# A change to a kernel

A Trainium2 kernel in raw Bass. Each change is traced through the code before it is run; then its result is given, and at the end why.

## The inputs

From the reference program:

~~~python
D_MODEL = 1024
BATCH = 1
SEQ = 1024
DEPTH = 1
ATT_HEADS = 4
ATT_QK_DIM = D_MODEL // 16
ATT_V_DIM = 2 * ATT_QK_DIM
ATT_WIDTH = ATT_HEADS * ATT_V_DIM
Q_COLS = ATT_HEADS * 2 * ATT_QK_DIM
Q_BLOCK = 128
LRU_WIDTH = D_MODEL // 4
LRU_BLOCKS = 4
LRU_BLOCK_DIM = LRU_WIDTH // LRU_BLOCKS
LRU_CONV = 4
LRU_C = 8.0
CONV_WIDTH = D_MODEL // 4
CONV_KERNEL = 31
COL_WIDTHS = (Q_COLS, Q_COLS, ATT_WIDTH, LRU_WIDTH, LRU_WIDTH, CONV_WIDTH, CONV_WIDTH)
IN_COLS = sum(COL_WIDTHS)
SPLIT_POINTS = tuple(sum(COL_WIDTHS[:i + 1]) for i in range(len(COL_WIDTHS) - 1))
V_START = 2 * Q_COLS
V_END = V_START + ATT_WIDTH
D_MIX = ATT_WIDTH + LRU_WIDTH + CONV_WIDTH
N_EXPERTS = 32
TOP_K = 4
D_EXPERT = D_MODEL
SWIGLU_LIMIT = 7.0
SWIGLU_ALPHA = 1.702
MOE_BLOCK = 128
LN_EPS = 1e-5
kernel_name = "hymba_style_diffattn_rglru_conformer_moe_deepnorm"
~~~

The reference program's inputs, by name, type and shape:

~~~text
x: float32 [1, 1024, 1024]
ln_in_g: float32 [1024]
ln_in_b: float32 [1024]
w_in: float32 [1, 1024, 2560]
lam_q1: float32 [1, 64]
lam_k1: float32 [1, 64]
lam_q2: float32 [1, 64]
lam_k2: float32 [1, 64]
subln_g: float32 [1, 128]
lru_conv_w: float32 [1, 4, 256]
lru_conv_b: float32 [1, 256]
lru_wa: float32 [1, 4, 64, 64]
lru_ba: float32 [1, 256]
lru_wx: float32 [1, 4, 64, 64]
lru_bx: float32 [1, 256]
lru_lambda: float32 [1, 256]
cf_conv_w: float32 [1, 31, 256]
cf_conv_b: float32 [1, 256]
cf_ln_g: float32 [1, 256]
cf_ln_b: float32 [1, 256]
w_out: float32 [1, 1024, 1024]
ln1_g: float32 [1, 1024]
ln1_b: float32 [1, 1024]
router_w: float32 [1, 1024, 32]
router_b: float32 [1, 32]
moe_w1: float32 [1, 32, 1024, 2048]
moe_b1: float32 [1, 32, 2048]
moe_w2: float32 [1, 32, 1024, 1024]
moe_b2: float32 [1, 32, 1024]
ln2_g: float32 [1, 1024]
ln2_b: float32 [1, 1024]
~~~

## The kernel

This version passes the check below. Parts that the changes do not touch are left out, as marked.

~~~python
import math
from contextlib import ExitStack
import concourse.bass as bass
from concourse import mybir
F32 = mybir.dt.float32
F32R = mybir.dt.float32r
F16 = mybir.dt.float16
BF16 = mybir.dt.bfloat16
I32 = mybir.dt.int32
U32 = mybir.dt.uint32
ALU = mybir.AluOpType
ACT = mybir.ActivationFunctionType
AX = mybir.AxisListType
P = 128
D = 1024
S = 1024
KT = D // P
TT = S // P
HALF = 512
EPS = 1e-5
ALPHA = 2.0 ** 0.25
HEADS = 4
DK = D // 16
# ... lines 24 to 28 left out
GROUP = D // 4
CT = GROUP // P
LRU_TAPS, CF_TAPS = 4, 31
LRU_C = 8.0
EXPERTS = 32
TOP_K = 4
LIMIT = 7.0
SWIGLU_ALPHA = 1.702
CAP = 256
# ... lines 38 to 44 stand in the diff
TILES = (1, 2)
BIG = 1 << 20
IN_PIECES = ["cf_a", "cf_b", "lru_x", "lru_y", "v0", "v1", "q0", "q1", "k0", "k1"]
IN_COLUMN = {"q0": 0, "q1": 256, "k0": 512, "k1": 768, "v0": 1024, "v1": 1280,
             "lru_x": 1536, "lru_y": 1792, "cf_a": 2048, "cf_b": 2304}
FRONT_SLOTS = 4
# ... lines 51 to 60 stand in the diff
    jobs += [(("mean", h), "dve") for h in range(2)]
    jobs += [(("v", t), "act") for t in (4, 5)]
    jobs += [(("gate", 0, w, h), "act") for w in ("a", "x") for h in range(2)]
    jobs += [(("v", t), "act") for t in (6, 7)]
    jobs += [(("var", h), "act") for h in range(2)]
    jobs += [(("in", "q0", c, h), "act") for c in range(CT) for h in range(2)]
    jobs += [(("gate", 1, w, h), "act") for w in ("a", "x") for h in range(2)]
    jobs += [(("in", p, c, h), "act") for p in ("q1", "k0", "k1") for c in range(CT) for h in range(2)]
    units = [(h, q) for h in range(HEADS) for q in range(TT)]
    for u, (h, q) in enumerate(units):
        jobs += [(("pT", h, q, g), "act") for g in range(q // 4 + 1)]
        if u:
            jobs += [(("o",) + units[u - 1], "dve")]
    jobs += [(("o",) + units[-1], "dve")]
    jobs += [(("oT", h, g), "act") for h in range(HEADS) for g in range(2)]
    for t in range(TT + 1):
        if t < TT:
            jobs += [(("mix", t, c), "dve") for c in range(2)]
        if t:
            jobs += [(("h1T", t - 1, g), "act") for g in range(2)] + [(("logit", t - 1), "dve")]
    jobs += [("rank", "dve")]
    return jobs
def hybrid_layer(nc, x, ln_in_g, ln_in_b, w_in, lam_q1, lam_k1, lam_q2, lam_k2, subln_g,
                 lru_conv_w, lru_conv_b, lru_wa, lru_ba, lru_wx, lru_bx, lru_lambda,
                 cf_conv_w, cf_conv_b, cf_ln_g, cf_ln_b, w_out, ln1_g, ln1_b,
                 router_w, router_b, moe_w1, moe_b1, moe_w2, moe_b2, ln2_g, ln2_b, out):
# ... lines 87 to 89 left out
    for engine in ("act", "dve"):
# ... lines 91 to 94 left out
    h1_rows = nc.dram_tensor("h1_rows", [S, D], F32).ap()
    b1_parts = nc.dram_tensor("b1_parts", [EXPERTS, 2, 2 * D], F32).ap()
    b2_parts = nc.dram_tensor("b2_parts", [EXPERTS, 2, D], F32).ap()
# ... lines 98 to 100 left out
    h1_tiles = h1_rows.rearrange("(t p) d -> p t d", p=P)
# ... lines 102 to 106 left out
    with ctx:
# ... lines 108 to 112 left out
        def sem(name):
            return ctx.enter_context(nc.semaphore(name))
        ring = sb("ring", [P, PIECES, KT * PIECE])
        h_res = sb("h_res", [P, TT, D])
        big = sb("big", [P, KT, S])
        scr = sb("scr", [P, 4, S])
        cfb = sb("cfb", [P, CT, S])
        lrx = sb("lrx", [P, CT, S])
        def slot(s):
            return ring[:, s, :].rearrange("p (k n) -> p k n", k=KT)
        x_in = ring[:, 6:10, :].rearrange("p s (t d) -> p (s t) d", d=D)
        b1_rows = ring[0:EXPERTS, 10, :]
        b2_rows = ring[0:EXPERTS, 11, D:2 * D]
        chan_rows = ring[0:CHAN_ROWS, 11, 0:GROUP]
        dpar_rows = ring[0:2 * KT + 1, 11, GROUP:GROUP + P]
        lam_in = ring[:, 11, HALF:HALF + 4 * DK].rearrange("p (a n) -> p a n", a=4)
        qT = ring[:, 6:8, :].rearrange("p s (h t) -> p (s h) t", h=2)
        kT = ring[:, 8:10, :].rearrange("p s (h t) -> p (s h) t", h=2)
        v = ring[:, 10:12, :].rearrange("p s (t n) -> p (s t) n", n=HALF)
        lry = ring[:, 4, :].rearrange("p (i s) -> p i s", i=CT)
        cfa = ring[:, 5, :].rearrange("p (i s) -> p i s", i=CT)
        pT = ring[:, 5, :].rearrange("p (b k q) -> p b k q", b=2, k=TT)
        hT = big
# ... lines 136 to 138 left out
        xc, ga, gx, mul = (scr[:, i, :] for i in range(4))
        alibi = scr[:, 2, :]
        h1T = big[:, 4, :].rearrange("p (k q) -> p k q", k=KT)
# ... lines 142 to 147 left out
        def alias(name, base, base_name, first, shape):
            row = 4 * math.prod(base.shape[2:])
            return nc.alloc_sbuf_tensor_at(name, shape, F32R, offset=at[base_name] + first * row)
        high = alias("high", ring, "ring", 4, [P, SPLIT, HK, HALF])
        low = alias("low", ring, "ring", 8, [P, SPLIT, HK, HALF])
# ... lines 153 to 162 stand in the diff
        lin = scr[:, 3, :].rearrange("p (t n) -> p t n", t=2)
        pick = scr[:, 2, :].bitcast(F16).rearrange("p (t s) -> p t s", t=TT)
        y_got = big[:, :, :].rearrange("p (b k) s -> p b k s", b=2)
        ident = sb("ident", [P, P])
        eps_t = sb("eps_t", [P, 1])
        pad = sb("pad", [P, 16])
        chan_mean = sb("chan_mean", [P, P])
        before = sb("before", [P, P], BF16)
        ones = sb("ones", [P, P], BF16)
        chan = sb("chan", [P, CT, CHAN_ROWS])
        dpar = sb("dpar", [P, 2 * KT + 1])
        ones_r = sb("ones_r", [P, P], F32R)
        gate_w = sb("gate_w", [P, 2, CT, P])
        router = sb("router", [P, KT, EXPERTS])
        router_bias = sb("router_bias", [P, EXPERTS])
        lam_s = sb("lam_s", [P, 8])
        soft = sb("soft", [P, 6, CT])
        decay = sb("decay", [P, 2, CT])
# ... lines 181 to 221 left out
        iota_g = sb("iota_g", [P, TABLE])
        iota_s = sb("iota_s", [P, CAP], F16)
        token_at = sb("token_at", [P, 2], I32)
        ps = ctx.enter_context(nc.psum_tensor("ps", [P, 8, HALF], F32))
# ... lines 226 to 231 stand in the diff
        w_loaded = [sem(f"w_loaded{i}") for i in range(FRONT_SLOTS)]
        raw_loaded = [sem(f"raw_loaded{i}") for i in range(RAW)]
        norm_loaded = [sem(f"norm_loaded{i}") for i in range(3)]
        const_ready = sem("const_ready")
# ... lines 236 to 257 left out
        soft_s = sem("soft_s")
        lam_s1 = sem("lam_s1")
# ... lines 260 to 274 left out
        h1_stored = sem("h1_stored")
# ... lines 276 to 278 left out
        alpha_ready = sem("alpha_ready")
# ... lines 280 to 287 left out
        high_ready = sem("high_ready")
        low_by_dve = sem("low_by_dve")
        low_by_pool = sem("low_by_pool")
# ... lines 291 to 302 left out
        b1_high = sem("b1_high")
# ... lines 304 to 306 left out
        ones_r_ready = sem("ones_r_ready")
# ... lines 308 to 315 left out
        def by_tiles(eng, left, body):
            with eng.If(left < P + 1):
                body(TILES[0])
            with eng.Else():
                body(TILES[1])
# ... lines 321 to 341 stand in the diff
            eng.wait_ge(job_full, NUMBER[name] + 1)
        def was_read(eng, name):
            eng.wait_ge(read_by[READER[name]], ORDINAL[name] + 1)
        @block.sync
        def _(sp):
            def w_in_piece(i):
                name = IN_PIECES[i]
                if i >= FRONT_SLOTS:
                    full(sp, LAST_USE[IN_PIECES[i - FRONT_SLOTS]])
                c = IN_COLUMN[name]
                sp.dma_start(slot(i % FRONT_SLOTS), w_in_v[:, :, c:c + PIECE]).then_inc(w_loaded[i % FRONT_SLOTS], 16)
            for i in range(4):
                sp.dma_start(x_in[:, 2 * i:2 * i + 2, :], x_tiles[:, 2 * i:2 * i + 2, :]).then_inc(x_loaded[i], 16)
            for i in range(len(IN_PIECES)):
                w_in_piece(i)
                if i == 1:
                    sp.dma_start(norm_rows[:, 0, :], ln_in_g.partition_broadcast(P)).then_inc(norm_loaded[0], 16)
                    sp.dma_start(norm_rows[:, 1, :], ln_in_b.partition_broadcast(P)).then_inc(norm_loaded[0], 16)
            for i in range(4):
                last = max(n for n in range(len(IN_PIECES)) if n % FRONT_SLOTS == i)
                full(sp, LAST_USE[IN_PIECES[last]])
                sp.dma_start(slot(i), w_out_v[:, :, i * PIECE:(i + 1) * PIECE]).then_inc(w_loaded[i], 16)
            full(sp, ("o",) + UNITS[-1])
            sp.wait_ge(score_read, 2 * len(UNITS))
            sp.dma_start(norm_rows[:, 0, :], ln1_g[0].partition_broadcast(P)).then_inc(norm_loaded[1], 16)
            sp.dma_start(norm_rows[:, 1, :], ln1_b[0].partition_broadcast(P)).then_inc(norm_loaded[1], 16)
            def expert_piece(e, n):
                p = n % PIECES
                if p < 8:
                    c, kh = (p // 2 % 2) * D + (p // 4) * HALF, p % 2
                    src = w1_v[e, :, HK * kh:HK * (kh + 1), c:c + HALF]
                else:
                    c, kh = (p % 2) * HALF, (p - 8) // 2
# ... lines 375 to 400 stand in the diff
            sp.wait_ge(out_stored, 16 * TT)
            sp.wait_ge(h1_stored, 16 * TT)
        @block.gpsimd
        def _(pool):
# ... lines 405 to 409 left out
            step(nc.gpsimd.memset(ident[:, :], 0.0))
            nc.gpsimd.affine_select(out=ident[:, :], in_=ident[:, :], compare_op=ALU.not_equal, fill=1.0,
                                    base=0, pattern=[[-1, P]], channel_multiplier=1).then_inc(const_ready, 1)
            step(nc.gpsimd.memset(gate_w[:, :, :, :], 0.0))
            for w, src in enumerate((lru_wa, lru_wx)):
                for i in range(CT):
                    for b in range(2):
                        pool.dma_start(gate_w[64 * b:64 * b + 64, w, i, 64 * b:64 * b + 64],
                                       src[0, 2 * i + b]).then_inc(gate_w_loaded, 16)
            nc.gpsimd.memset(chan_mean[:, :], 1.0 / GROUP)
            nc.gpsimd.memset(ones_t[:, :], 1.0)
            step(nc.gpsimd.memset(ones[:, :], 1.0))
            nc.gpsimd.affine_select(out=before[:, :], in_=ones[:, :], compare_op=ALU.is_gt, fill=0.0,
# ... lines 423 to 429 left out
            nc.gpsimd.iota(token_no[:, :], pattern=[[P, TT]], base=0, channel_multiplier=1,
                           allow_small_or_imprecise_dtypes=True).then_inc(const_ready, 1)
            pool.wait_ge(b1_high, 1)
            nc.gpsimd.tensor_tensor(b1_split[1], b1_rows, b1_split[0].bitcast(F32), ALU.subtract)
            nc.gpsimd.tensor_tensor(b2_split[1], b2_rows, b2_split[0].bitcast(F32), ALU.subtract).then_inc(b1_low, 1)
            pool.wait_ge(norm_loaded[0], 32)
            full(pool, ("hT", 1, KT - 1))
            for t in range(TT):
                step(nc.gpsimd.tensor_tensor(h_res[:, t, :], h_res[:, t, :], norm_rows[:, 0, :], ALU.mult))
                nc.gpsimd.tensor_tensor(h_res[:, t, :], h_res[:, t, :], norm_rows[:, 1, :],
                                        ALU.add).then_inc(h_rows_ready, 1)
# ... lines 441 to 461 left out
            pool.wait_ge(h1_stored, 16 * TT)
# ... lines 463 to 472 left out
            total = pool.value_load(ends_i[0:1, EXPERTS - 1:EXPERTS], min_val=EXPERTS, max_val=MAX_BLOCKS)
            with pool.Fori(0, total) as g:
# ... lines 475 to 487 left out
                pool.wait_ge(piece_done, g * PIECES + 7)
# ... lines 489 to 494 left out
            pool.wait_ge(xT_read, total * 2 + 2)
            pool.wait_ge(x_got, total * 32 + 32)
            pool.wait_ge(bias_loaded[0], total * 16 + 16)
            pool.wait_ge(y_stored, total * 32 + 32)
# ... lines 499 to 507 left out
        @block.scalar
        def _(act):
            n = [0]
            def step(ins):
# ... lines 512 to 526 stand in the diff
            for dst, src in loads:
                act.dma_start(dst, src).then_inc(params_loaded, 16)
            def finish(ins, name):
                ins.then_inc(read_by["act"], 1)
            act.wait_ge(eps_ready, 1)
            for hf in range(2):
                act.wait_ge(mean_ready, hf + 1)
                nc.scalar.activation(std[:, 4 * hf:4 * hf + 4], mv[:, 4 * hf:4 * hf + 4, 1], ACT.Sqrt,
                                     bias=eps_t[:, 0:1]).then_inc(std_ready, 1)
                act.wait_ge(norm_ready, hf + 1)
# ... lines 537 to 544 stand in the diff
            step(nc.scalar.mul(gain_o[:, :], dpar[:, 2 * KT:2 * KT + 1], 1.0 - LAM_INIT))
            def hT_read(hf, k):
# ... lines 547 to 565 stand in the diff
                full(act, name)
                if p == "cf_a":
                    finish(nc.scalar.copy(cfa[:, c, cols], bank(name)), name)
                elif p == "cf_b":
                    finish(nc.scalar.activation(cfb[:, c, cols], bank(name), ACT.Sigmoid), name)
                elif p == "lru_x":
                    finish(nc.scalar.copy(lrx[:, c, cols], bank(name)), name)
                elif p == "lru_y":
                    finish(nc.scalar.activation(lry[:, c, cols], bank(name), ACT.Gelu_apprx_tanh), name)
                else:
                    dst = qT if p[0] == "q" else kT
                    if (p, c, h) == ("q0", 0, 0):
                        act.wait_ge(b1_stored, 64)
                    finish(nc.scalar.copy(dst[:, 2 * int(p[1]) + c, cols], bank(name)), name)
            def v_read(t):
                full(act, ("v", t))
                finish(nc.scalar.copy(v[:, t, :], bank(("v", t))), None)
            def gate_read(i):
                for w, dst, row in (("a", ga, ROW_BA), ("x", gx, ROW_BX)):
                    for h in range(2):
                        full(act, ("gate", i, w, h))
                        if i and w == "a" and not h:
                            act.wait_ge(lru_ready, i)
                        finish(nc.scalar.activation(dst[:, h * HALF:(h + 1) * HALF], bank(("gate", i, w, h)),
                                                    ACT.Sigmoid, bias=chan[:, i, row:row + 1]), None)
# ... lines 591 to 593 left out
                step(nc.scalar.activation(mul, ga, ACT.Exp, scale=decay[:, 1, i:i + 1]))
                nc.scalar.activation(ga, ga, ACT.Exp, scale=decay[:, 0, i:i + 1]).then_inc(decays, 1)
                act.wait_ge(one_minus, i + 1)
                nc.scalar.activation(mul, mul, ACT.Sqrt).then_inc(root, 1)
            for p in ("cf_a", "cf_b"):
                for c in range(CT):
# ... lines 600 to 605 stand in the diff
            for p in ("lru_x", "lru_y"):
                for c in range(CT):
                    for h in range(2):
                        in_read(p, c, h)
            act.wait_ge(b1_low, 1)
            for i in range(2):
                act.dma_start(b1_parts[:, i, :], b1_split[i].bitcast(F32)).then_inc(b1_stored, 16)
                act.dma_start(b2_parts[:, i, :], b2_split[i].bitcast(F32)).then_inc(b1_stored, 16)
# ... lines 614 to 616 left out
            for h in range(2):
                was_read(act, ("mean", h))
                nc.scalar.activation(cfa[:, :, h * HALF:(h + 1) * HALF], cfb[:, :, h * HALF:(h + 1) * HALF],
# ... lines 620 to 622 left out
            for h in range(2):
                if not h:
                    full(act, ("var", 1))
                finish(nc.scalar.activation(cfa[:, 0, h * HALF:(h + 1) * HALF], bank(("var", h)), ACT.Sqrt,
                                            bias=eps_t[:, 0:1]), None)
            for c in range(CT):
# ... lines 629 to 632 left out
            for i in range(CT):
                nc.scalar.activation(cfb[:, i, :], cfb[:, i, :], ACT.Silu, bias=chan[:, i, ROW_CF_BETA:ROW_CF_BETA + 1],
                                     scale=chan[:, i, ROW_CF_G:ROW_CF_G + 1]).then_inc(cf_ready, 1)
            for p in ("q1", "k0", "k1"):
                for c in range(CT):
                    for h in range(2):
                        in_read(p, c, h)
            def exps(u):
                h, q = UNITS[u]
                act.wait_ge(top_ready, u + 1)
                for c in range(2):
                    m = maps[:, u % 2, c, 0:(q + 1) * P]
                    nc.scalar.activation(m, m, ACT.Exp, bias=ntop[:, u % 2, c:c + 1], scale=SCALE,
                                         accum_out=mass[:, u % 2, c:c + 1]).then_inc(exp_ready, 1)
            def map_read(u):
                h, q = UNITS[u]
                for g in range(q // 4 + 1):
                    k = min(4, q + 1 - 4 * g)
                    full(act, ("pT", h, q, g))
                    finish(nc.scalar.copy(pT[:, u % 2, 4 * g:4 * g + k, :],
                                          bank(("pT", h, q, g))[:, 0:k * P].rearrange("p (k q) -> p k q", q=P)), None)
# ... lines 654 to 660 left out
            for h in range(HEADS):
                for g in range(2):
                    full(act, ("oT", h, g))
                    finish(nc.scalar.activation(oT[:, h, g * HALF:(g + 1) * HALF], bank(("oT", h, g)), ACT.Copy,
                                                scale=gain_o[:, 0:1]), None)
            def h1T_read(t):
                for g in range(2):
                    full(act, ("h1T", t, g))
                    finish(nc.scalar.copy(h1T[:, 4 * g:4 * g + 4, :],
                                          bank(("h1T", t, g)).rearrange("p (k q) -> p k q", q=P)), None)
            for t in range(TT):
# ... lines 672 to 675 left out
                act.wait_ge(mix_norm, t + 1)
                nc.scalar.activation(h_res[:, t, :], h_res[:, t, :], ACT.Identity, bias=shift[:, t:t + 1],
                                     scale=inv[:, t:t + 1]).then_inc(mix_normed, 1)
            h1T_read(TT - 1)
            def split_high(g, n):
# ... lines 681 to 704 stand in the diff
                left = act.value_load(left_i[0:1, bass.ds(g, 1)], min_val=-BIG, max_val=BIG)
                row = act.value_load(row_i[0:1, bass.ds(g, 1)], min_val=0, max_val=S * TOP_K)
                def body(tiles):
                    def sigmoid(c):
                        act.wait_ge(hidden_read, g * 4 + (2 * c + 1))
# ... lines 710 to 713 left out
                    def aT_read_high(c):
                        act.wait_ge(aT_full, g * 2 + (c + 1))
                        dst = act_high[:, HK * c:HK * (c + 1), 0:tiles * P].rearrange("p k (t n) -> p t k n", n=P)
                        src = ps[:, 4 + 2 * c:4 + 2 * c + tiles, :].rearrange("p t (k n) -> p t k n", n=P)
                        nc.scalar.copy(dst, src).then_inc(aT_high_ready, 1)
                    def y_take(c):
                        act.wait_ge(piece_done, g * PIECES + (11 + c))
                        nc.scalar.copy(y_out[:, 0:tiles, c * HALF:(c + 1) * HALF],
                                       ps[:, 2 * c:2 * c + tiles, :]).then_inc(y_read, 1)
                    split_high(g, 4)
                    split_high(g, 5)
                    sigmoid(0)
                    split_high(g, 6)
                    split_high(g, 7)
                    split_high(g, 8)
                    split_high(g, 9)
                    aT_read_high(0)
                    sigmoid(1)
                    split_high(g, 10)
                    split_high(g, 11)
                    for th in range(2):
                        xT_read_high(g + 1, th)
                    split_high(g, 12)
                    aT_read_high(1)
                    split_high(g, 13)
                    act.wait_ge(y_stored, g * 32 + 32)
                    y_take(0)
                    split_high(g, 14)
                    y_take(1)
                    split_high(g, 15)
                    act.wait_ge(y_read, g * 2 + 4)
                    if tiles > 1:
                        act.dma_start(y_rows[bass.ds(row + P, P), :], y_out[:, 1, :]).then_inc(y_stored, 16)
                    else:
                        act.sem_inc(y_stored, 16)
# ... lines 749 to 754 stand in the diff
                nc.scalar.activation(h_res[:, t, :], h_res[:, t, :], ACT.Identity, bias=shift[:, t:t + 1],
                                     scale=inv[:, t:t + 1]).then_inc(fin_normed, 1)
        @block.vector
        def _(dve):
# ... lines 759 to 768 left out
            def finish(ins):
                ins.then_inc(read_by["dve"], 1)
            V.memset(eps_t[:, :], EPS).then_inc(eps_ready, 1)
            def row_stats(src, t):
                for c in range(2):
                    mark(V.bn_stats(stats[:, t % 2, 6 * c:6 * c + 6], src[:, c * HALF:(c + 1) * HALF]))
# ... lines 775 to 779 left out
            for hf in range(2):
                for t in range(4 * hf, 4 * hf + 4):
                    dve.wait_ge(x_loaded[t // 2], 16)
                    last = row_stats(x_in[:, t, :], t)
                    if t % 4 < 3:
                        mark(last)
                    else:
                        last.then_inc(mean_ready, 1)
# ... lines 788 to 793 stand in the diff
                                             scale=1.0, scalar=0.0, op0=ALU.mult, op1=ALU.add,
                                             accum_out=lam_s[:, i:i + 1])
                if i:
# ... lines 797 to 803 stand in the diff
            V.tensor_tensor(soft[:, 0, :], lam_c, soft[:, 4, :], ALU.min).then_inc(soft_s, 1)
            dve.wait_ge(soft_s, 2)
            V.tensor_scalar(soft[:, 2, :], soft[:, 1, :], 1.0, None, ALU.add).then_inc(soft_s, 1)
            dve.wait_ge(soft_s, 4)
            step(V.tensor_scalar(soft[:, 5, :], soft[:, 2, :], -1.0, 1e-30, ALU.add, ALU.max))
            step(V.reciprocal(soft[:, 5, :], soft[:, 5, :]))
            step(V.tensor_tensor(soft[:, 5, :], soft[:, 5, :], soft[:, 3, :], ALU.mult))
            step(V.scalar_tensor_tensor(soft[:, 2, :], soft[:, 2, :], 1.0, soft[:, 5, :], ALU.is_equal, ALU.add))
            step(V.tensor_tensor(soft[:, 2, :], soft[:, 2, :], soft[:, 1, :], ALU.mult))
            step(V.scalar_tensor_tensor(soft[:, 2, :], soft[:, 4, :], 0.0, soft[:, 2, :], ALU.max, ALU.add))
            V.tensor_scalar(decay[:, 0, :], soft[:, 2, :], -LRU_C, None, ALU.mult)
            V.tensor_scalar(decay[:, 1, :], soft[:, 2, :], -2.0 * LRU_C, None, ALU.mult).then_inc(decay_ready, 1)
            dve.wait_ge(lam_s1, 2)
# ... lines 817 to 829 stand in the diff
            settle()
            def tap(out_t, in_t, i, row, back, first_bias=None):
                w = chan[:, i, row:row + 1]
                if first_bias is not None:
                    return V.tensor_scalar(out_t, in_t, w, chan[:, i, first_bias:first_bias + 1], ALU.mult, ALU.add)
                return V.scalar_tensor_tensor(out_t[:, back:], in_t[:, :S - back], w, out_t[:, back:], ALU.mult, ALU.add)
            for j in range(CF_TAPS):
                for i in range(CT):
# ... lines 838 to 850 left out
            def lru(i):
                dve.wait_ge(decays, i + 1)
                step(V.tensor_scalar(mul, mul, -1.0, 1.0, ALU.mult, ALU.add))
                V.tensor_scalar(mul, mul, 1e-30, None, ALU.max).then_inc(one_minus, 1)
                step(V.tensor_tensor(gx, gx, xc, ALU.mult))
                dve.wait_ge(root, i + 1)
                step(V.tensor_tensor(gx, gx, mul, ALU.mult))
                step(V.tensor_tensor_scan(lrx[:, i, :], ga, gx, 0.0, ALU.mult, ALU.add))
                V.tensor_tensor(lrx[:, i, :], lrx[:, i, :], lry[:, i, :], ALU.mult).then_inc(lru_ready, 1)
            was_read(dve, ("in", "lru_y", 1, 1))
            dve.wait_ge(h_rows_ready, TT)
            lru_conv(0)
            for h in range(2):
                full(dve, ("mean", h))
                cols = slice(h * HALF, (h + 1) * HALF)
                mark(V.tensor_tensor(cfb[:, 0, cols], cfb[:, 0, cols], bank(("mean", h)), ALU.subtract))
# ... lines 867 to 892 left out
            def combine(u):
# ... lines 894 to 899 left out
                V.scalar_tensor_tensor(maps[:, u % 2, 0, 0:nk], maps[:, u % 2, 1, 0:nk], coef[:, u % 2, :],
                                       maps[:, u % 2, 0, 0:nk], ALU.mult, ALU.add).then_inc(map_ready, 1)
            def o_read(u):
# ... lines 903 to 907 left out
                V.tensor_tensor_reduce(out=sq_out[:, :], in0=o, in1=o, scale=1.0, scalar=0.0, op0=ALU.mult,
                                       op1=ALU.add, accum_out=o_sq[:, u:u + 1]).then_inc(o_ready, 1)
# ... lines 910 to 924 left out
            def mix_read(t):
# ... lines 926 to 931 left out
                row_stats(h_res[:, t, :], t).then_inc(mix_mean, 1)
# ... lines 933 to 938 left out
                V.tensor_tensor(h_res[:, t, :], h_res[:, t, :], norm_rows[:, 1, :], ALU.add).then_inc(h1_ready, 1)
# ... lines 940 to 954 left out
            def pick_block(g, expert):
                own = rank_of[:, bass.ds(expert, 1), :].rearrange("p e t -> p (e t)")
                V.tensor_scalar(rank_now[:, :], own, offset_f[:, bass.ds(g, 1)], None, ALU.add).then_inc(rank_step, 1)
# ... lines 958 to 1032 left out
            dve.wait_ge(low_by_dve, 3)
            total = dve.value_load(ends_i[0:1, EXPERTS - 1:EXPERTS], min_val=EXPERTS, max_val=MAX_BLOCKS)
            with dve.Fori(0, total) as g:
                left = dve.value_load(left_i[0:1, bass.ds(g, 1)], min_val=-BIG, max_val=BIG)
                after = dve.value_load(expert_i[0:1, bass.ds(g + 1, 1)], min_val=0, max_val=EXPERTS - 1)
                def body(tiles):
                    def clip(c, part):
                        dve.wait_ge(piece_done, g * PIECES + (4 * c + 2 * part + 2))
                        dst = (glu, lin)[part]
                        V.tensor_scalar(dst[:, 0:tiles, :], ps[:, 2 * part:2 * part + tiles, :], LIMIT,
                                        -LIMIT if part else None, ALU.min,
                                        ALU.max if part else ALU.bypass).then_inc(hidden_read, 1)
                    def product(c):
# ... lines 1046 to 1050 left out
                        V.scalar_tensor_tensor(lin[:, 0:tiles, :], lin[:, 0:tiles, :], 1.0, sig[:, 0:tiles, :],
                                               ALU.add, ALU.mult).then_inc(act_rows, 1)
                    def aT_read_low(c):
                        dve.wait_ge(aT_high_ready, g * 2 + (c + 1))
                        part = act_low[:, HK * c:HK * (c + 1), 0:tiles * P].rearrange("p k (t n) -> p t k n", n=P)
                        src = ps[:, 4 + 2 * c:4 + 2 * c + tiles, :].rearrange("p t (k n) -> p t k n", n=P)
                        rounded = act_high[:, HK * c:HK * (c + 1), 0:tiles * P].bitcast(F32)\
                            .rearrange("p k (t n) -> p t k n", n=P)
                        V.tensor_tensor(part, src, rounded, ALU.subtract).then_inc(aT_read, 1)
# ... lines 1060 to 1072 left out
                    split_low(dve, V, g, 10)
                    xT_read_low(g + 1)
                    split_low(dve, V, g, 12)
                    aT_read_low(1)
                    split_low(dve, V, g, 13)
# ... lines 1078 to 1086 stand in the diff
                                                    h_res[:, t, :], ALU.mult, ALU.add))
                    row_stats(h_res[:, t, :], t).then_inc(summed, 1)
                    dve.wait_ge(summed, t + 1)
                    dve.wait_ge(fin_std, t + 1)
                    norm_terms(t, t + 1).then_inc(fin_norm, 1)
                if t:
                    dve.wait_ge(fin_normed, t)
                    step(V.tensor_tensor(h_res[:, t - 1, :], h_res[:, t - 1, :], norm_rows[:, 0, :], ALU.mult))
                    V.tensor_tensor(h_res[:, t - 1, :], h_res[:, t - 1, :], norm_rows[:, 1, :], ALU.add).then_inc(out_ready, 1)
        @block.tensor
        def _(pe):
            T = nc.tensor
            def begin(name):
                if NUMBER[name] >= 4:
                    was_read(pe, JOBS[NUMBER[name] - 4][0])
# ... lines 1102 to 1112 stand in the diff
                    begin(("hT", hf, k))
                    for t in range(4):
                        if not k:
                            pe.wait_ge(normed, 4 * hf + t + 1)
                        last = T.transpose(bank(("hT", hf, k))[:, t * P:(t + 1) * P],
                                           h_res[:, 4 * hf + t, k * P:(k + 1) * P], ident[:, :])
                    end(last)
# ... lines 1120 to 1123 left out
            def in_write(p, c, h):
                name = ("in", p, c, h)
                w = loaded(p)
                begin(name)
                for k in range(KT):
                    last = T.matmul(bank(name), w[:, k, c * P:(c + 1) * P], hT[:, k, h * HALF:(h + 1) * HALF],
                                    start=k == 0, stop=k == KT - 1)
                end(last)
            def v_write(t):
                begin(("v", t))
                for c in range(2):
                    w = loaded(f"v{c}")
                    for k in range(KT):
                        last = T.matmul(bank(("v", t))[:, c * PIECE:(c + 1) * PIECE], hT[:, k, t * P:(t + 1) * P],
                                        w[:, k, :], start=k == 0, stop=k == KT - 1)
                end(last)
            def gate_write(i):
                pe.wait_ge(gate_w_loaded, 16 * 2 * CT * 2)
                pe.wait_ge(xc_ready, i + 1)
                for w, wn in enumerate(("a", "x")):
                    for h in range(2):
                        begin(("gate", i, wn, h))
                        end(T.matmul(bank(("gate", i, wn, h)), gate_w[:, w, i, :], xc[:, h * HALF:(h + 1) * HALF],
                                     start=True, stop=True))
            def channel_sum(kind, src):
                for h in range(2):
                    begin((kind, h))
                    if kind == "var":
                        pe.wait_ge(squared, h + 1)
                    for i in range(CT):
                        last = T.matmul(bank((kind, h)), chan_mean[:, :], src[:, i, h * HALF:(h + 1) * HALF],
                                        start=i == 0, stop=i == CT - 1)
                    end(last)
            hT_write(0)
            was_read(pe, ("hT", 0, KT - 1))
            was_read(pe, ("hT", 0, KT - 2))
            for p in ("cf_a", "cf_b"):
                for c in range(CT):
                    in_write(p, c, 0)
# ... lines 1163 to 1168 stand in the diff
            for p in ("lru_x", "lru_y"):
                for c in range(CT):
                    for h in range(2):
                        in_write(p, c, h)
            for t in range(4):
                v_write(t)
            pe.wait_ge(const_ready, 2)
# ... lines 1176 to 1183 left out
            for c in range(CT):
# ... lines 1185 to 1187 left out
            for p in ("q1", "k0", "k1"):
                for c in range(CT):
                    for h in range(2):
                        in_write(p, c, h)
            def scores(u):
                h, q = UNITS[u]
                for c in range(2):
                    if u:
                        pe.wait_ge(score_read, 2 * (u - 1) + c + 1)
                    for b in range(q // 4 + 1):
                        nk = min(HALF, (q + 1) * P - b * HALF)
                        last = T.matmul(ps[:, 2 * c + b, 0:nk], qT[DK * c:DK * (c + 1), h, q * P:(q + 1) * P],
                                        kT[DK * c:DK * (c + 1), h, b * HALF:b * HALF + nk], start=True, stop=True)
# ... lines 1201 to 1236 left out
            def mix_write(t):
                for c in range(2):
                    begin(("mix", t, c))
                    for i in (2 * c, 2 * c + 1):
                        if not t:
                            pe.wait_ge(w_loaded[i], BEFORE[i])
                        for k in range(KT):
                            src = oT[:, k, :] if k < 4 else lrx[:, k - 4, :] if k < 6 else cfb[:, k - 6, :]
# ... lines 1245 to 1262 left out
            pe.wait_ge(cf_ready, CT)
            pe.wait_ge(lru_ready, CT)
# ... lines 1265 to 1271 left out
            for t in range(TT + 1):
                dst = bank("rank")[:, t * EXPERTS:(t + 1) * EXPERTS]
# ... lines 1274 to 1295 left out
            pe.wait_ge(ones_r_ready, 1)
            pe.wait_ge(tables_ready, 1)
            total = pe.value_load(ends_i[0:1, EXPERTS - 1:EXPERTS], min_val=EXPERTS, max_val=MAX_BLOCKS)
            with pe.Fori(0, total) as g:
                left = pe.value_load(left_i[0:1, bass.ds(g, 1)], min_val=-BIG, max_val=BIG)
                def body(tiles):
                    def piece(p):
# ... lines 1303 to 1315 left out
                        for t in range(tiles):
                            dst = ps[:, 2 * part + t, :]
# ... lines 1318 to 1379 left out
~~~

## The check

Each version is built for the chip and then run in the instruction-level simulator with its race detector on. The run must end, and the outputs must be finite and agree with the reference within bounds. A version can fail by a data race, a semaphore race, a deadlock, NaN or inf, wrong values, a read of memory that it has not written, or a refusal by the build. The simulator fills memory that was never written with NaN and refuses most reads of bytes that still belong to an earlier tile.

## Change 1, to the kernel above

~~~diff
--- before.py
+++ after.py
@@ -38,7 +38,8 @@
 PIECE = 256
 HK = KT // 2
 PIECES = 12
-RAW = 3
+RAW = 6
+POOL_TURN = 3
 SPLIT = 4
 MAX_BLOCKS = (S * TOP_K + EXPERTS * CAP) // CAP
 TABLE = MAX_BLOCKS + 1
@@ -51,10 +52,10 @@
 ROW_LRU_W, ROW_LRU_B, ROW_BA, ROW_BX, ROW_LAMBDA = 0, 4, 5, 6, 7
 ROW_CF_W, ROW_CF_B, ROW_CF_G, ROW_CF_BETA, CHAN_ROWS = 8, 39, 40, 41, 42
 def evacuation_jobs():
-    jobs = [("chan", "act"), ("dpar", "act")]
+    jobs = [("dpar", "act")]
     jobs += [(("hT", 0, k), "act" if k % 2 else "dve") for k in range(KT)]
     jobs += [(("in", p, c, 0), "act") for p in ("cf_a", "cf_b") for c in range(CT)]
-    jobs += [(("hT", 1, k), "act" if k % 2 else "dve") for k in range(KT)]
+    jobs += [(("hT", 1, k), "act" if k % 2 else "dve") for k in range(KT)] + [("chan", "act")]
     jobs += [(("in", p, c, 1), "act") for p in ("cf_a", "cf_b") for c in range(CT)]
     jobs += [(("in", p, c, h), "act") for p in ("lru_x", "lru_y") for c in range(CT) for h in range(2)]
     jobs += [(("v", t), "act") for t in range(4)]
@@ -153,10 +154,11 @@
         xT_high, xT_low, act_high, act_low = (
             alias(name, big, "big", 2 * i, [P, KT, CAP]) for i, name in enumerate(("xT_high", "xT_low", "act_high", "act_low")))
         bias_now = alias("bias_now", cfb, "cfb", 0, [P, 2, 2, HALF])
-        raw = ring[:, 0:RAW, :].rearrange("p s (k n) -> p s k n", k=HK)
+        raw = [ring[:, i, :].rearrange("p (k n) -> p k n", k=HK) for i in range(3)] + \
+            [h_res[:, 2 * i:2 * i + 2, :].rearrange("p a (b n) -> p (a b) n", n=HALF) for i in range(3)]
         b1_split = [low[0:EXPERTS, i].rearrange("p k n -> p (k n)") for i in range(2)]
         b2_split = [high[0:EXPERTS, 2].rearrange("p k n -> p (k n)")[:, i * D:(i + 1) * D] for i in range(2)]
-        x_rows = ring[:, RAW, :].rearrange("p (t d) -> p t d", d=D)
+        x_rows = ring[:, 3, :].rearrange("p (t d) -> p t d", d=D)
         y_out = lrx
         glu = scr[:, 0, :].rearrange("p (t n) -> p t n", t=2)
         sig = scr[:, 1, :].rearrange("p (t n) -> p t n", t=2)
@@ -226,6 +228,7 @@
         def bank(name):
             return ps[:, 4 + NUMBER[name] % 4, :]
         x_loaded = [sem(f"x_loaded{i}") for i in range(4)]
+        dpar_loaded = sem("dpar_loaded")
         params_loaded = sem("params_loaded")
         gate_w_loaded = sem("gate_w_loaded")
         gather_go = sem("gather_go")
@@ -321,21 +324,21 @@
         LAST_USE = {p: ("v", TT - 1) if p[0] == "v" else ("in", p, CT - 1, 1) for p in IN_PIECES}
         USES = [sum(n % FRONT_SLOTS == i for n in range(len(IN_PIECES))) for i in range(FRONT_SLOTS)]
         BEFORE = [16 * (uses + 1) for uses in USES]
-        PARAM_LOADS = 16 * 20
+        PARAM_LOADS = 16 * 17
         def by_pool(n):
-            return n % RAW == RAW - 1
+            return n % POOL_TURN == POOL_TURN - 1
         def raw_count(g, n):
             return g * (16 * PIECES // RAW) + 16 * (n // RAW + 1)
         def high_count(g, n):
             return g * PIECES + (n + 1)
         def wait_low(eng, g, n):
             if by_pool(n):
-                eng.wait_ge(low_by_pool, g * (PIECES // RAW) + (n // RAW + 1))
+                eng.wait_ge(low_by_pool, g * (PIECES // POOL_TURN) + (n // POOL_TURN + 1))
             else:
-                eng.wait_ge(low_by_dve, g * (2 * PIECES // RAW) + (2 * (n // RAW) + n % RAW + 1))
+                eng.wait_ge(low_by_dve, g * (2 * PIECES // POOL_TURN) + (2 * (n // POOL_TURN) + n % POOL_TURN + 1))
         def split_low(eng, ops, g, n):
             eng.wait_ge(high_ready, high_count(g, n))
-            ops.tensor_tensor(low[:, n % SPLIT], raw[:, n % RAW], high[:, n % SPLIT].bitcast(F32),
+            ops.tensor_tensor(low[:, n % SPLIT], raw[n % RAW], high[:, n % SPLIT].bitcast(F32),
                               ALU.subtract).then_inc(low_by_pool if by_pool(n) else low_by_dve, 1)
         block = ctx.enter_context(nc.Block())
         def full(eng, name):
@@ -375,26 +378,33 @@
                     src = w2_v[e, :, HK * kh:HK * (kh + 1), c:c + HALF]
                 if not isinstance(e, int):
                     src = src.rearrange("a p k n -> (a p) k n")
-                sp.dma_start(raw[:, n % RAW], src).then_inc(raw_loaded[n % RAW], 16)
+                sp.dma_start(raw[n % RAW], src).then_inc(raw_loaded[n % RAW], 16)
             for t in range(TT):
                 sp.wait_ge(h1_ready, t + 1)
                 sp.dma_start(h1_tiles[:, t, :], h_res[:, t, :]).then_inc(h1_stored, 16)
             full(sp, ("mix", TT - 1, 1))
-            for n in range(RAW):
+            for n in range(3):
                 expert_piece(0, n)
-            wait_low(sp, 0, 0)
-            expert_piece(0, RAW)
+            sp.wait_ge(h1_stored, 16 * TT)
+            full(sp, ("h1T", TT - 1, 1))
+            for n in range(3, RAW):
+                expert_piece(0, n)
             sp.wait_ge(tables_ready, 1)
             total = sp.value_load(ends_i[0:1, EXPERTS - 1:EXPERTS], min_val=EXPERTS, max_val=MAX_BLOCKS)
             with sp.Fori(0, total) as g:
                 now = sp.value_load(expert_i[0:1, bass.ds(g, 1)], min_val=0, max_val=EXPERTS - 1)
                 after = sp.value_load(expert_i[0:1, bass.ds(g + 1, 1)], min_val=0, max_val=EXPERTS - 1)
-                for n in range(RAW + 1, RAW + 1 + PIECES):
+                for n in range(RAW, RAW + PIECES):
                     wait_low(sp, g, n - RAW)
                     expert_piece(bass.ds(now if n < PIECES else after, 1), n)
             sp.wait_ge(y_stored, total * 32 + 32)
             sp.dma_start(norm_rows[:, 0, :], ln2_g[0].partition_broadcast(P)).then_inc(norm_loaded[2], 16)
+            wait_low(sp, total, 3)
             sp.dma_start(norm_rows[:, 1, :], ln2_b[0].partition_broadcast(P)).then_inc(norm_loaded[2], 16)
+            for i in range(4):
+                if i < 3:
+                    sp.wait_ge(raw_loaded[3 + i], total * 32 + 16)
+                sp.dma_start(h_res[:, 2 * i:2 * i + 2, :], h1_tiles[:, 2 * i:2 * i + 2, :]).then_inc(x_loaded[i], 16)
             for t in range(TT):
                 sp.wait_ge(out_ready, t + 1)
                 sp.dma_start(out_tiles[:, t, :], h_res[:, t, :]).then_inc(out_stored, 16)
@@ -512,15 +522,17 @@
                 n[0] += 1
                 ins.then_inc(act_step, 1)
                 act.wait_ge(act_step, n[0])
+            for dst, src in ((dpar_rows[0:KT, :], ln_in_g.rearrange("(k p) -> k p", p=P)),
+                             (dpar_rows[KT:2 * KT, :], ln_in_b.rearrange("(k p) -> k p", p=P)),
+                             (dpar_rows[2 * KT:2 * KT + 1, :], subln_g)):
+                act.dma_start(dst, src).then_inc(dpar_loaded, 16)
             loads = [
                 (chan_rows[ROW_LRU_W:ROW_LRU_W + LRU_TAPS, :], lru_conv_w[0]), (chan_rows[ROW_LRU_B:ROW_LRU_B + 1, :], lru_conv_b),
                 (chan_rows[ROW_BA:ROW_BA + 1, :], lru_ba), (chan_rows[ROW_BX:ROW_BX + 1, :], lru_bx),
                 (chan_rows[ROW_LAMBDA:ROW_LAMBDA + 1, :], lru_lambda),
                 (chan_rows[ROW_CF_W:ROW_CF_W + CF_TAPS, :], cf_conv_w[0]), (chan_rows[ROW_CF_B:ROW_CF_B + 1, :], cf_conv_b),
                 (chan_rows[ROW_CF_G:ROW_CF_G + 1, :], cf_ln_g), (chan_rows[ROW_CF_BETA:ROW_CF_BETA + 1, :], cf_ln_b),
-                (dpar_rows[0:KT, :], ln_in_g.rearrange("(k p) -> k p", p=P)),
-                (dpar_rows[KT:2 * KT, :], ln_in_b.rearrange("(k p) -> k p", p=P)),
-                (dpar_rows[2 * KT:2 * KT + 1, :], subln_g), (b1_rows, moe_b1[0]), (b2_rows, moe_b2[0]),
+                (b1_rows, moe_b1[0]), (b2_rows, moe_b2[0]),
                 (router[:, :, :], router_w[0].rearrange("(k p) e -> p k e", p=P)),
                 (router_bias[:, :], router_b[0].partition_broadcast(P)),
             ] + [(lam_in[:, i, :], a[0].partition_broadcast(P)) for i, a in enumerate((lam_q1, lam_k1, lam_q2, lam_k2))]
@@ -537,8 +549,6 @@
                 for t in range(4 * hf, 4 * hf + 4):
                     nc.scalar.activation(h_res[:, t, :], x_in[:, t, :], ACT.Identity, bias=shift[:, t:t + 1],
                                          scale=inv[:, t:t + 1]).then_inc(normed, 1)
-            full(act, "chan")
-            finish(nc.scalar.copy(chan[:, :, :], bank("chan")[:, 0:CT * CHAN_ROWS].rearrange("p (i r) -> p i r", i=CT)), "chan")
             full(act, "dpar")
             finish(nc.scalar.copy(dpar[:, :], bank("dpar")[:, 0:2 * KT + 1]), "dpar")
             act.wait_ge(read_by["act"], ORDINAL["dpar"] + 1)
@@ -547,19 +557,8 @@
                 full(act, ("hT", hf, k))
                 finish(nc.scalar.activation(hT[:, k, hf * HALF:(hf + 1) * HALF], bank(("hT", hf, k)), ACT.Identity,
                                             bias=dpar[:, KT + k:KT + k + 1], scale=dpar[:, k:k + 1]), None)
-            lam_c = chan[:, :, ROW_LAMBDA]
-            act.wait_ge(soft_s, 1)
-            nc.scalar.activation(soft[:, 1, :], soft[:, 0, :], ACT.Exp).then_inc(soft_s, 1)
-            act.wait_ge(soft_s, 3)
-            nc.scalar.activation(soft[:, 3, :], soft[:, 2, :], ACT.Ln).then_inc(soft_s, 1)
-            act.wait_ge(lam_s1, 1)
-            nc.scalar.activation(lam_s[:, 2:4], lam_s[:, 0:2], ACT.Exp).then_inc(lam_s1, 1)
             for k in range(1, KT, 2):
                 hT_read(0, k)
-            nc.scalar.copy(b1_split[0], b1_rows)
-            nc.scalar.copy(b2_split[0], b2_rows).then_inc(b1_high, 1)
-            act.wait_ge(const_ready, 2)
-            nc.scalar.copy(ones_r[0:2, :], ones[0:2, :]).then_inc(ones_r_ready, 1)
             def in_read(p, c, h):
                 name = ("in", p, c, h)
                 cols = slice(h * HALF, (h + 1) * HALF)
@@ -600,6 +599,20 @@
                     in_read(p, c, 0)
             for k in range(1, KT, 2):
                 hT_read(1, k)
+            full(act, "chan")
+            finish(nc.scalar.copy(chan[:, :, :], bank("chan")[:, 0:CT * CHAN_ROWS].rearrange("p (i r) -> p i r", i=CT)), "chan")
+            act.wait_ge(params_loaded, PARAM_LOADS)
+            lam_c = chan[:, :, ROW_LAMBDA]
+            act.wait_ge(soft_s, 1)
+            nc.scalar.activation(soft[:, 1, :], soft[:, 0, :], ACT.Exp).then_inc(soft_s, 1)
+            act.wait_ge(soft_s, 3)
+            nc.scalar.activation(soft[:, 3, :], soft[:, 2, :], ACT.Ln).then_inc(soft_s, 1)
+            act.wait_ge(lam_s1, 1)
+            nc.scalar.activation(lam_s[:, 2:4], lam_s[:, 0:2], ACT.Exp).then_inc(lam_s1, 1)
+            nc.scalar.copy(b1_split[0], b1_rows)
+            nc.scalar.copy(b2_split[0], b2_rows).then_inc(b1_high, 1)
+            act.wait_ge(const_ready, 2)
+            nc.scalar.copy(ones_r[0:2, :], ones[0:2, :]).then_inc(ones_r_ready, 1)
             for p in ("cf_a", "cf_b"):
                 for c in range(CT):
                     in_read(p, c, 1)
@@ -681,24 +694,21 @@
                 act.wait_ge(raw_loaded[n % RAW], raw_count(g, n))
                 if n >= SPLIT:
                     act.wait_ge(piece_done, g * PIECES + (n - SPLIT + 1))
-                nc.scalar.copy(high[:, n % SPLIT], raw[:, n % RAW]).then_inc(high_ready, 1)
+                nc.scalar.copy(high[:, n % SPLIT], raw[n % RAW]).then_inc(high_ready, 1)
             def xT_read_high(g, th):
                 act.wait_ge(xT_full, g * 2 + (th + 1))
                 nc.scalar.copy(xT_high[:, :, th * P:(th + 1) * P],
                                ps[:, 4 + 2 * th:6 + 2 * th, :].rearrange("p b (k n) -> p (b k) n", n=P))\
                     .then_inc(xT_high_ready, 1)
-            for n in range(RAW):
+            for n in range(3):
                 split_high(0, n)
             act.wait_ge(gate_diff, 1)
             nc.scalar.activation(gates[:, :, :], gates[:, :, :], ACT.Exp).then_inc(gate_exp, 1)
             nc.scalar.copy(pad[:, 3:4], eps_t[:, :]).then_inc(y_read, 2)
             nc.scalar.copy(pad[:, 4:5], eps_t[:, :]).then_inc(y_stored, 32)
-            split_high(0, RAW)
+            split_high(0, 3)
             for th in range(2):
                 xT_read_high(0, th)
-            act.wait_ge(h1_stored, 16 * TT)
-            for t in range(TT):
-                nc.scalar.mul(h_res[:, t, :], h_res[:, t, :], ALPHA).then_inc(alpha_ready, 1)
             act.wait_ge(tables_ready, 1)
             total = act.value_load(ends_i[0:1, EXPERTS - 1:EXPERTS], min_val=EXPERTS, max_val=MAX_BLOCKS)
             with act.Fori(0, total) as g:
@@ -749,6 +759,9 @@
                     act.dma_start(y_rows[bass.ds(row, P), :], y_out[:, 0, :]).then_inc(y_stored, 16)
                 by_tiles(act, left, body)
             for t in range(TT):
+                act.wait_ge(x_loaded[t // 2], 32)
+                nc.scalar.mul(h_res[:, t, :], h_res[:, t, :], ALPHA).then_inc(alpha_ready, 1)
+            for t in range(TT):
                 act.wait_ge(summed, t + 1)
                 nc.scalar.activation(std[:, t:t + 1], mv[:, t, 1:2], ACT.Sqrt, bias=eps_t[:, 0:1]).then_inc(fin_std, 1)
                 act.wait_ge(fin_norm, t + 1)
@@ -788,6 +801,14 @@
                 dve.wait_ge(mean_ready, hf + 1)
                 dve.wait_ge(std_ready, hf + 1)
                 norm_terms(4 * hf, 4 * hf + 4).then_inc(norm_ready, 1)
+            was_read(dve, "dpar")
+            def hT_read(hf, k):
+                full(dve, ("hT", hf, k))
+                finish(V.tensor_scalar(hT[:, k, hf * HALF:(hf + 1) * HALF], bank(("hT", hf, k)),
+                                       dpar[:, k:k + 1], dpar[:, KT + k:KT + k + 1], ALU.mult, ALU.add))
+            for hf in range(2):
+                for k in range(0, KT, 2):
+                    hT_read(hf, k)
             dve.wait_ge(params_loaded, PARAM_LOADS)
             for i in range(2):
                 ins = V.tensor_tensor_reduce(out=sq_out[:, 0:DK], in0=lam_in[:, 2 * i, :], in1=lam_in[:, 2 * i + 1, :],
@@ -797,7 +818,6 @@
                     ins.then_inc(lam_s1, 1)
                 else:
                     step(ins)
-            was_read(dve, "dpar")
             was_read(dve, "chan")
             lam_c = chan[:, :, ROW_LAMBDA]
             step(V.tensor_scalar(soft[:, 4, :], lam_c, -1.0, None, ALU.mult))
@@ -817,13 +837,6 @@
             step(V.tensor_tensor(lam_s[:, 4:5], lam_s[:, 3:4], lam_s[:, 2:3], ALU.subtract))
             step(V.tensor_scalar(lam_s[:, 5:6], lam_s[:, 4:5], -LAM_INIT, None, ALU.add))
             neg_lam = lam_s[:, 5:6]
-            def hT_read(hf, k):
-                full(dve, ("hT", hf, k))
-                finish(V.tensor_scalar(hT[:, k, hf * HALF:(hf + 1) * HALF], bank(("hT", hf, k)),
-                                       dpar[:, k:k + 1], dpar[:, KT + k:KT + k + 1], ALU.mult, ALU.add))
-            for hf in range(2):
-                for k in range(0, KT, 2):
-                    hT_read(hf, k)
             was_read(dve, ("in", "cf_b", 1, 1))
             for i in range(CT):
                 mark(V.tensor_tensor(cfa[:, i, :], cfa[:, i, :], cfb[:, i, :], ALU.mult))
@@ -1078,9 +1091,9 @@
                     split_low(dve, V, g, 15)
                 by_tiles(dve, left, body)
             dve.wait_ge(norm_loaded[2], 32)
-            dve.wait_ge(alpha_ready, TT)
             for t in range(TT + 1):
                 if t < TT:
+                    dve.wait_ge(alpha_ready, t + 1)
                     for k in range(TOP_K):
                         dve.wait_ge(got[4 * (t % 2) + k], 16 * (t // 2 + 1))
                         step(V.scalar_tensor_tensor(h_res[:, t, :], y_got[:, t % 2, k, :], gates[:, t, k:k + 1],
@@ -1102,11 +1115,7 @@
             def end(ins):
                 ins.then_inc(job_full, 1)
             pe.wait_ge(const_ready, 1)
-            pe.wait_ge(params_loaded, PARAM_LOADS)
-            for i in range(CT):
-                last = T.transpose(bank("chan")[:, i * CHAN_ROWS:(i + 1) * CHAN_ROWS], chan_rows[:, i * P:(i + 1) * P],
-                                   ident[0:CHAN_ROWS, 0:CHAN_ROWS])
-            end(last)
+            pe.wait_ge(dpar_loaded, 48)
             end(T.transpose(bank("dpar")[:, 0:2 * KT + 1], dpar_rows, ident[0:2 * KT + 1, 0:2 * KT + 1]))
             def hT_write(hf):
                 for k in range(KT):
@@ -1163,6 +1172,12 @@
             hT_write(1)
             was_read(pe, ("hT", 1, KT - 1))
             was_read(pe, ("hT", 1, KT - 2))
+            pe.wait_ge(params_loaded, PARAM_LOADS)
+            begin("chan")
+            for i in range(CT):
+                last = T.transpose(bank("chan")[:, i * CHAN_ROWS:(i + 1) * CHAN_ROWS], chan_rows[:, i * P:(i + 1) * P],
+                                   ident[0:CHAN_ROWS, 0:CHAN_ROWS])
+            end(last)
             for p in ("cf_a", "cf_b"):
                 for c in range(CT):
                     in_write(p, c, 1)
~~~

### Trace

1. Hunks in order.
- Constants: `RAW` 3→6, new `POOL_TURN = 3`.
- Job list: "chan" moves from first to after the `("hT", 1, k)` jobs, which renumbers jobs and PSUM banks.
- `raw` becomes a list of three ring slots and three `h_res` tile pairs; `x_rows` stays on ring slot 3.
- New semaphore `dpar_loaded`; `PARAM_LOADS` becomes 16*17; the split counts use `POOL_TURN`.
- SP: prefetch of pieces 0..5, loop range 6..17, and a reload of `h_res` from `h1_tiles` at the end.
- ACT: dpar loads first; chan, soft, lam and b1 work later; the ALPHA scaling moves behind the loop.
- DVE: hT reads come first; `alpha_ready` is waited per tile.
- PE: the chan transposes move behind `hT_write(1)`.

2. Load counts. `loads` holds 9 chan rows (LRU_W, LRU_B, BA, BX, LAMBDA, CF_W, CF_B, CF_G, CF_BETA), 2 biases, 2 router entries and 4 lambda entries: 17, matching `PARAM_LOADS = 16 * 17`. The three dpar DMAs give 48, matching `pe.wait_ge(dpar_loaded, 48)`. Each wait asks for the full sum, so the Trainium skill's DMA page, where only the full count means landed data, is satisfied.

3. Job numbering. dpar is 0 (bank 4), hT(0,k) 1..8, the first cf half 9..12, hT(1,k) 13..20, chan 21 (bank 5), the second cf half 22..25. PE issues exactly this order. hT(0,3), number 4, waits for the dpar read. `begin("chan")` waits for job 17, hT(1,4), read by DVE. Number 25 returns to bank 5 and waits for the chan read. ACT finishes dpar, odd hT(0), the cf halves, odd hT(1), then chan, the order of its ordinals; DVE finishes the even hT jobs in order. No bank is shared without a wait.

4. Can the new front order deadlock? DVE reads hT(0) and hT(1) before the lambda work. hT(1) needs PE, which needs the ACT cf reads, and those come before ACT waits on `soft_s`. ACT then copies chan and waits `soft_s` 1. DVE has passed its hT reads, runs the reduces, passes `was_read(dve, "chan")` and increments `soft_s`. The counts run DVE 1, ACT 2, DVE 3, ACT 4. `lam_s1` runs DVE 1, ACT 2. Pool waits for `b1_high` after its constant increments, while ACT's `const_ready` wait of 2 needs only constants made earlier. No cycle appears.

5. Do delayed readers still find their bytes? `b1_rows` is ring slot 10; `chan_rows`, `lam_in` and `b2_rows` are in slot 11; `v` overwrites both. ACT writes `v` only after `b1_low`, and after copying chan (PE transpose finished) and passing `lam_s1` 1 (DVE reduces finished). ACT reads `b1_rows` after the added `params_loaded` wait. `b1_split[0]` lies in ring 8 and `b2_split` in ring 6, both under `x_in`. The `x_in` consumers finished before `normed`, which PE waited on to make the hT banks ACT has since received. `q0` and the later q/k copies stay behind `b1_stored` 64.

6. Removed cover: ACT's early wait on `ORDINAL["dpar"] + 1` used to cover the chan copy too. Is ACT's later bias read of `chan` still ordered? `gate_read` waits for a gate job; PE made it after `xc_ready`, which follows DVE's `was_read(dve, "chan")`. The chain reaches the chan copy's completion. dpar itself is still waited by ACT, and DVE now waits `was_read(dve, "dpar")` before its first hT read.

7. New raw shapes. A ring slot has 2048 elements, seen as [P,4,512]. `h_res[:, 2i:2i+2, :]` has 2×1024 elements and, as `p (a b) n` with n=512, is also [P,4,512]. All are F32 in SBUF, so DMA, ACT copy and both subtract engines may use them. All printed uses index `raw[n % RAW]`.

8. First writes into `h_res`. Pieces 0..2 go to the ring after `full(sp, ("mix", TT - 1, 1))`. Before pieces 3..5, SP waits `h1_stored` 128 and `full(sp, ("h1T", TT - 1, 1))`. PE's last transpose from `h_res` is then complete, the DMA stores have read it, and DVE's final additions preceded `h1_ready`. ACT's `split_high(0, 3)` waits `raw_loaded[3]` 16, whose chain needs only h1T jobs, which ACT drains earlier.

9. Loop counts. `raw_count` adds 32 per block, two loads per slot. At g=0, piece 4 waits slot 4 at 16; piece 9 waits slot 3 at 32; piece 15 waits slot 3 at 48, after loads 3, 9 and 15. At g=5, piece 15 waits 208: 1+10+2=13 loads, 13*16=208. SP loads n after `wait_low(sp, g, n - 6)`, and the low split follows the high split, so both readers have left the slot. Low counts: `low_by_dve` 3 at first (0,1,3), then 4,6,7,9,10,12,13,15, eight per block, equal to `2 * PIECES // POOL_TURN`; `low_by_pool` 1 at first, then 5,8,11,14, four per block. For piece 11 in block 0 Pool's wait is 3+1=4, matching 2,5,8,11.

10. Could the lead of six pieces cause a stall? SP's wait for low(g,11) needs only splits of pieces already loaded (up to 16 by then). ACT's waits inside a block for pieces 4 and 5 use data loaded one block earlier. Expert choice: n<12 takes `now`, n=12..17 takes `after`, which suits six pieces of prefetch. The initial pieces 4 and 5 use expert 0, as pieces 0..3 did; block 0 belongs to expert 0, since `min_val=EXPERTS` gives every expert a block.

11. End of the loop. After `total` blocks, slot 3 holds piece 3 of the next turn, which was split as piece 15; slots 4 and 5 hold unused prefetches. SP waits `wait_low(sp, total, 3)`: DVE count total*8+3, exactly the last low split. The reload then waits `raw_loaded[3+i]` at total*32+16, that is 2*total+1 loads each. Both readers and earlier DMA writes are closed before tiles 0..5 are overwritten. Tiles 6,7 were never used as raw and their readers ended in step 8.

12. Values at the tail. `h1_tiles` was stored completely before any overwrite, and SP waited 128 on it. ACT waits `x_loaded[t // 2]` 32 (16 from the start plus 16), scales, and increments `alpha_ready`; DVE waits t+1 before adding into tile t. The early `x_loaded` waits of 16 finished long before, so no increment can meet the wrong one. ACT scales all tiles before it waits for `summed`, and no scaling needs DVE's work after the loop.

13. `norm_rows` placement and the Pool splits are in left-out lines. The added wait before the second row delays that load, and its chain needs no later SP work. The old early scaling fed only the DVE wait among the printed lines.

14. The forecast is a pass. The riskiest new access is the reload of `h_res[:, 0:2, :]` over raw slot 3; it is closed by `wait_low(sp, total, 3)` together with `sp.wait_ge(raw_loaded[3 + i], total * 32 + 16)`. The remaining risk lies in left-out lines that may use `RAW` or `alpha_ready`.

Verdict before the run: it passes the check (chance of passing: 85 in 100).

### Result

The version passed the check.

## Why change 1 passed

A near version failed with a data race:

~~~text
RaceCondition: Single-core race (core 0)
WRITE(h_res) without proper synchronization with prior op READ(h_res) which is DVE instruction #1416, but this WRITE is only synchronized with DVE instructions through #1414. The current op is SDMA packets on HWDGE queue of SP (qSPDynamicHW) engines 0,1,2,3,4,5,6,7,8,9,10,11,12,13,14,15 (#432 on engine 0).
Prior Instruction I-2743 : DVE TensorTensor wait:S[high_ready]>=R[DVE_tmp_2740] out=[dt.float32r@low_50_set+6144:[[8192, 128], [1, 2048]]] in=[dt.float32@h_res_set:[[8192, 128], [1, 2048]], dt.float32@high_49_set+6144:[[8192, 128], [1, 2048]]] op=AluOpType.subtract  update:S[low_by_dve]++1
[cut]
~~~

From that version to this one:

~~~diff
--- before.py
+++ after.py
@@ -399,10 +399,11 @@
                     expert_piece(bass.ds(now if n < PIECES else after, 1), n)
             sp.wait_ge(y_stored, total * 32 + 32)
-            for i in range(RAW):
-                sp.wait_ge(raw_loaded[i], total * 32 + 16)
+            sp.dma_start(norm_rows[:, 0, :], ln2_g[0].partition_broadcast(P)).then_inc(norm_loaded[2], 16)
+            wait_low(sp, total, 3)
+            sp.dma_start(norm_rows[:, 1, :], ln2_b[0].partition_broadcast(P)).then_inc(norm_loaded[2], 16)
             for i in range(4):
+                if i < 3:
+                    sp.wait_ge(raw_loaded[3 + i], total * 32 + 16)
                 sp.dma_start(h_res[:, 2 * i:2 * i + 2, :], h1_tiles[:, 2 * i:2 * i + 2, :]).then_inc(x_loaded[i], 16)
-            sp.dma_start(norm_rows[:, 0, :], ln2_g[0].partition_broadcast(P)).then_inc(norm_loaded[2], 16)
-            sp.dma_start(norm_rows[:, 1, :], ln2_b[0].partition_broadcast(P)).then_inc(norm_loaded[2], 16)
             for t in range(TT):
                 sp.wait_ge(out_ready, t + 1)
~~~

The riskiest point is the final reload of `h_res[:, 0:2, :]` from `h1_tiles`, because `raw` now places slot 3 on those tiles. In the loop, SP's last wait is `wait_low(sp, g, 11)`. Piece 15, the last load of slot 3 (15 % 6), was issued after `wait_low(sp, g, 9)`, and in the last block nothing waits for its own low split (an earlier block's piece 15 is waited for as piece 3 of the next block). `wait_low(sp, total, 3)` closes this. It asks `low_by_dve` for total*8+3, which counts pieces 0, 1 and 3 before the loop and eight DVE splits per block, piece 15 last. The DVE split waits on `high_ready`, so ACT's read of the slot is finished too.

After the loop the near version had the `y_stored` wait, which does not follow DVE's split of piece 15, and the `raw_loaded` waits, which show that loads landed and say nothing of readers. Its message names a DVE subtract reading 2048 elements at the start of `h_res`, with output at `low` +6144, which is `low[:, 3]`. That is piece 15, racing the SP DMA. The message names only SP's queue for the write, but the code leaves the reload: every piece that SP loads into these tiles in the loop waits for the low split of the slot's previous piece.

Slots 4 and 5 hold prefetches 16 and 17 that no split reads. Their last readers, pieces 10 and 11, are covered by the loop's waits, and `raw_loaded` orders the prefetch writes before the reload. The deciding rule comes from the code and the message: a DMA may overwrite a buffer that a compute engine reads only once the issuing engine is synchronized with the last reader, here by a wait on that reader's increment.

The trace in hindsight. The forecast was right. Step 11 decided it, with the DVE count from step 9: 3 + 8*total is the last low split, and each slot has 2*total+1 loads, so total*32+16. Step 14 named the very tiles and wait that the near version's message concerns. Step 10 rests partly on a guess: `min_val=EXPERTS` is only a bound given to `value_load`, and the table code is left out; the pass supports the prefetch from expert 0 for this input. Step 13 left `norm_rows` placement and the Pool splits open, and step 14 left unseen uses of `RAW` and `alpha_ready`; the pass settles these for the simulator only, and the chip is not run.

To carry over. When a prefetch ring is extended over a buffer that is reloaded after the loop, check that the reload waits for the last reader of each shared slot, including the piece prefetched and already split for the next turn, and not only for the completion of its load.
